# Attention weighted-sum stage rewritten: plain fp32 probabilities and values, normalisation moved from GpSimd to VectorE, engine loops reordered

A Trainium2 kernel in raw Bass, reviewed for correctness before it was run.

## The reference

~~~python
import jax, jax.numpy as jnp
from jax import lax
import numpy as np
D_MODEL = 1024
BATCH = 1
SEQ = 1024
DEPTH = 1
DEC_BATCH = 1
DEC_SEQ = 512
PAST_LEN = 128
ATTN_WIDTH = D_MODEL // 2
CONV_WIDTH = D_MODEL - ATTN_WIDTH
HEAD_DIM = 64
N_HEADS = ATTN_WIDTH // HEAD_DIM
N_KV_HEADS = 2
KV_GROUP = N_HEADS // N_KV_HEADS
KV_WIDTH = N_KV_HEADS * HEAD_DIM
IN_WIDTH = ATTN_WIDTH + 2 * KV_WIDTH + 2 * CONV_WIDTH
CONV_K = 31
GRID_W = 64
ROPE_THETA = 10000.0
AXIS_DIM = HEAD_DIM // 2
Q_BLOCK = 128
N_EXPERTS = 16
EXPERT_FF = 2 * D_MODEL
CAPACITY_FACTOR = 2
EPS = 1e-6
kernel_name = "hymba_attn_conformer_ec_moe_encoder"
def rms_norm(x, g):
    xf = x.astype(jnp.float32)
    y = xf * lax.rsqrt(jnp.mean(xf * xf, axis=-1, keepdims=True) + EPS)
    return (y * g.astype(jnp.float32)).astype(x.dtype)
def layer_norm(x, g, b):
    xf = x.astype(jnp.float32)
    mu = jnp.mean(xf, axis=-1, keepdims=True)
    xc = xf - mu
    y = xc * lax.rsqrt(jnp.mean(xc * xc, axis=-1, keepdims=True) + EPS)
    return (y * g.astype(jnp.float32) + b.astype(jnp.float32)).astype(x.dtype)
def axial_rope(n_tokens):
    rows = n_tokens // GRID_W
    row = jnp.repeat(jnp.arange(rows, dtype=jnp.float32), GRID_W)
    col = jnp.tile(jnp.arange(GRID_W, dtype=jnp.float32), rows)
    inv_freq = ROPE_THETA ** (-jnp.arange(0, AXIS_DIM, 2, dtype=jnp.float32) / AXIS_DIM)
    ang = jnp.concatenate([row[:, None] * inv_freq, col[:, None] * inv_freq], axis=-1)
    return jnp.cos(ang), jnp.sin(ang)
def apply_rope(x, cos, sin):
    xf = x.astype(jnp.float32).reshape(x.shape[:-1] + (HEAD_DIM // 2, 2))
    x0, x1 = xf[..., 0], xf[..., 1]
    c = cos[None, :, None, :]
    s = sin[None, :, None, :]
    out = jnp.stack([x0 * c - x1 * s, x0 * s + x1 * c], axis=-1).reshape(x.shape)
    return out.astype(x.dtype)
def blocked_attention(q, k, v):
    B, S, H, Dh = q.shape
    nb = S // Q_BLOCK
    qb = q.reshape(B, nb, Q_BLOCK, N_KV_HEADS, KV_GROUP, Dh).transpose(1, 0, 2, 3, 4, 5)
    scale = HEAD_DIM ** -0.5
    def one_block(qblk):
        s = jnp.einsum('bqkgd,bskd->bkgqs', qblk, k, preferred_element_type=jnp.float32) * scale
        p = jax.nn.softmax(s, axis=-1)
        return jnp.einsum('bkgqs,bskd->bqkgd', p.astype(v.dtype), v)
    o = lax.map(one_block, qb)
    return o.transpose(1, 0, 2, 3, 4, 5).reshape(B, S, H * Dh)
def conformer_conv(cv, cg, dw_w, dw_b, ln_g, ln_b):
    u = cv * jax.nn.sigmoid(cg)
    u = lax.conv_general_dilated(
        u, dw_w[:, None, :].astype(u.dtype), window_strides=(1,),
        padding=[(CONV_K // 2, CONV_K // 2)],
        dimension_numbers=('NWC', 'WIO', 'NWC'),
        feature_group_count=CONV_WIDTH) + dw_b.astype(u.dtype)
    u = layer_norm(u, ln_g, ln_b)
    return jax.nn.silu(u)
def expert_choice_ffn(h, w_router, w_gate, w_up, w_down):
    B, S, D = h.shape
    n = B * S
    cap = CAPACITY_FACTOR * n // N_EXPERTS
    hf = h.reshape(n, D)
    logits = jnp.einsum('nd,de->en', hf, w_router, preferred_element_type=jnp.float32)
    aff = jax.nn.softmax(logits, axis=0)
    gate, idx = lax.top_k(aff, cap)
    xg = hf[idx]
    a = jnp.einsum('ecd,edf->ecf', xg, w_gate)
    b = jnp.einsum('ecd,edf->ecf', xg, w_up)
    out = jnp.einsum('ecf,efd->ecd', jax.nn.silu(a) * b, w_down) * gate[..., None].astype(h.dtype)
    y = jnp.zeros_like(hf).at[idx.reshape(-1)].add(out.reshape(-1, D))
    return y.reshape(B, S, D)
def encoder_layer(x, cos, sin, attn_norm_g, w_in, q_norm_g, k_norm_g, conv_dw_w, conv_dw_b,
                  conv_ln_g, conv_ln_b, attn_out_g, conv_out_g, w_out, ffn_norm_g,
                  w_router, w_gate, w_up, w_down):
    B, S, _ = x.shape
    h = rms_norm(x, attn_norm_g)
    proj = h @ w_in
    q, k, v, cv, cg = jnp.split(proj, [ATTN_WIDTH, ATTN_WIDTH + KV_WIDTH, ATTN_WIDTH + 2 * KV_WIDTH,
                                       ATTN_WIDTH + 2 * KV_WIDTH + CONV_WIDTH], axis=-1)
    q = q.reshape(B, S, N_HEADS, HEAD_DIM)
    k = k.reshape(B, S, N_KV_HEADS, HEAD_DIM)
    v = v.reshape(B, S, N_KV_HEADS, HEAD_DIM)
    q = apply_rope(rms_norm(q, q_norm_g), cos, sin)
    k = apply_rope(rms_norm(k, k_norm_g), cos, sin)
    attn = blocked_attention(q, k, v)
    conv = conformer_conv(cv, cg, conv_dw_w, conv_dw_b, conv_ln_g, conv_ln_b)
    mixed = jnp.concatenate([rms_norm(attn, attn_out_g), rms_norm(conv, conv_out_g)], axis=-1)
    x = x + mixed @ w_out
    x = x + expert_choice_ffn(rms_norm(x, ffn_norm_g), w_router, w_gate, w_up, w_down)
    return x
def encoder_trunk(x, attn_norm_g, w_in, q_norm_g, k_norm_g, conv_dw_w, conv_dw_b, conv_ln_g,
                  conv_ln_b, attn_out_g, conv_out_g, w_out, ffn_norm_g, w_router, w_gate, w_up, w_down):
    cos, sin = axial_rope(x.shape[1])
    for l in range(DEPTH):
        x = encoder_layer(x, cos, sin, attn_norm_g[l], w_in[l], q_norm_g[l], k_norm_g[l],
                          conv_dw_w[l], conv_dw_b[l], conv_ln_g[l], conv_ln_b[l],
                          attn_out_g[l], conv_out_g[l], w_out[l], ffn_norm_g[l],
                          w_router[l], w_gate[l], w_up[l], w_down[l])
    return x
def setup_inputs(seed: int = 0) -> dict:
    key = jax.random.key(seed)
    ks = jax.random.split(key, 20)
    f32 = jnp.float32
    def nrm(k, shape, scale):
        return jax.random.normal(k, shape, f32) * scale
    def gain(k, shape):
        return 1.0 + 0.02 * jax.random.normal(k, shape, f32)
    return {
        "x_prompt": nrm(ks[0], (BATCH, SEQ, D_MODEL), 1.0),
        "x_sample": nrm(ks[1], (DEC_BATCH, DEC_SEQ, D_MODEL), 1.0),
        "attn_norm_g": gain(ks[2], (DEPTH, D_MODEL)),
        "w_in": nrm(ks[3], (DEPTH, D_MODEL, IN_WIDTH), D_MODEL ** -0.5),
        "q_norm_g": gain(ks[4], (DEPTH, HEAD_DIM)),
        "k_norm_g": gain(ks[5], (DEPTH, HEAD_DIM)),
        "conv_dw_w": nrm(ks[6], (DEPTH, CONV_K, CONV_WIDTH), CONV_K ** -0.5),
        "conv_dw_b": nrm(ks[7], (DEPTH, CONV_WIDTH), 0.02),
        "conv_ln_g": gain(ks[8], (DEPTH, CONV_WIDTH)),
        "conv_ln_b": nrm(ks[9], (DEPTH, CONV_WIDTH), 0.02),
        "attn_out_g": gain(ks[10], (DEPTH, ATTN_WIDTH)),
        "conv_out_g": gain(ks[11], (DEPTH, CONV_WIDTH)),
        "w_out": nrm(ks[12], (DEPTH, D_MODEL, D_MODEL), D_MODEL ** -0.5),
        "ffn_norm_g": gain(ks[13], (DEPTH, D_MODEL)),
        "w_router": nrm(ks[14], (DEPTH, D_MODEL, N_EXPERTS), D_MODEL ** -0.5),
        "w_gate": nrm(ks[15], (DEPTH, N_EXPERTS, D_MODEL, EXPERT_FF), D_MODEL ** -0.5),
        "w_up": nrm(ks[16], (DEPTH, N_EXPERTS, D_MODEL, EXPERT_FF), D_MODEL ** -0.5),
        "w_down": nrm(ks[17], (DEPTH, N_EXPERTS, EXPERT_FF, D_MODEL), EXPERT_FF ** -0.5),
    }
def reference(x_prompt, x_sample, attn_norm_g, w_in, q_norm_g, k_norm_g, conv_dw_w, conv_dw_b,
              conv_ln_g, conv_ln_b, attn_out_g, conv_out_g, w_out, ffn_norm_g, w_router,
              w_gate, w_up, w_down):
    y_prompt = encoder_trunk(x_prompt, attn_norm_g, w_in, q_norm_g, k_norm_g, conv_dw_w, conv_dw_b,
                             conv_ln_g, conv_ln_b, attn_out_g, conv_out_g, w_out, ffn_norm_g,
                             w_router, w_gate, w_up, w_down)
    y_sample = encoder_trunk(x_sample, attn_norm_g, w_in, q_norm_g, k_norm_g, conv_dw_w, conv_dw_b,
                             conv_ln_g, conv_ln_b, attn_out_g, conv_out_g, w_out, ffn_norm_g,
                             w_router, w_gate, w_up, w_down)
    return (y_prompt, y_sample)
_drawn_inputs = setup_inputs
def setup_inputs(seed=0):
    import zlib
    import numpy as np
    out = dict(_drawn_inputs(seed))
    spreads = {}
    factors = {'q_norm_g': 4.269,
     'k_norm_g': 3.853,
     'conv_ln_g': 4.043,
     'conv_ln_b': 4.695,
     'attn_out_g': 4.389,
     'conv_out_g': 4.23,
     'ffn_norm_g': 4.272}
    for name, (base, spread) in spreads.items():
        noise = np.random.default_rng([zlib.crc32(name.encode()), seed]).standard_normal(out[name].shape)
        drawn = base * np.exp(spread * noise) if base else spread * noise
        out[name] = __import__('jax').numpy.asarray(drawn.astype(out[name].dtype))
    for name, factor in factors.items():
        out[name] = (out[name] * factor).astype(out[name].dtype)
    return out
~~~

## The kernel before

This version passed the check below.

Parts that the change does not touch are left out, as marked.

~~~python
from contextlib import ExitStack
import concourse.bass as bass
from concourse import mybir
import numpy as np
F32 = mybir.dt.float32
F32R = mybir.dt.float32r
U32 = mybir.dt.uint32
ALU = mybir.AluOpType
ACT = mybir.ActivationFunctionType
AX_X = mybir.AxisListType.X
P = 128
D = 1024
KD = D // P
N_PROMPT, N_SAMPLE = 1024, 512
TILES = (N_PROMPT + N_SAMPLE) // P
HD = 64
NH, NKV = 8, 2
AW = NH * HD
CW = D - AW
NC_CONV = CW // P
CONV_K = 31
PAD = CONV_K // 2
ROT_TILES = N_PROMPT // P
EPS = 1e-6
NE = 16
FF = 2 * D
CAP_P, CAP_S = 2 * N_PROMPT // NE, 2 * N_SAMPLE // NE
CAP = CAP_P + CAP_S
GROUPS = [(0, N_PROMPT // P, N_PROMPT, 0), (N_PROMPT // P, N_SAMPLE // P, N_SAMPLE, N_PROMPT + 2 * PAD)]
SLOT = N_PROMPT + N_SAMPLE + 4 * PAD
CHUNKS = 7
CCOLS = 256
SEL_ROWS = 48
SAMPLE_ROW = 32
COL_NORM, COL_TAP, COL_BIAS = 0, KD, KD + NC_CONV * CONV_K
COLS = COL_BIAS + NC_CONV
ROW_Q, ROW_K, ROW_LNG, ROW_LNB, ROW_MIX, ROW_FFN = 0, 2 * HD, 4 * HD, 4 * HD + CW, 4 * HD + 2 * CW, 4 * HD + 2 * CW + D
ROWS = ROW_FFN + D
EC = 24
CH = 2048
RAW_SLOTS, SPLIT_SLOTS = 4, 3
PAIRS = 8
TURN = 8
def encoder_layer_kernel(nc, x_prompt, x_sample, w_in, w_out, w_router, w_gate, w_up, w_down,
                         cols, rows, rotary, ident_in, y_prompt, y_sample):
    h_rows = nc.dram_tensor("h_rows", [N_PROMPT + N_SAMPLE, D], F32).ap()
# ... lines 47 to 58 left out
    with ExitStack() as ctx:
        def sem(name):
            return ctx.enter_context(nc.semaphore(name))
        def in_region(stack, name, shape, dt):
            return stack.enter_context(nc.sbuf_tensor(name, shape, dt))
        psum = ctx.enter_context(nc.psum_tensor("psum", [P, 8, 512], F32))
# ... lines 65 to 73 left out
        gates = in_region(ctx, "gates", [P, SEL_ROWS], F32)
        rows_p = in_region(ctx, "rows_p", [P, NE], U32)
        rows_s = in_region(ctx, "rows_s", [CAP_S, NE], U32)
        rows_sg = in_region(ctx, "rows_sg", [CAP_S, NE], U32)
        with ExitStack() as region:
            k_tok = in_region(region, "k_tok", [P, TILES, NKV * HD], F32)
            val = in_region(region, "val", [P, TILES, NKV, 2 * HD], F32R)
            with ExitStack() as ra:
                hT_hi = in_region(ra, "hT_hi", [P, KD, N_PROMPT], F32R)
                hT_lo = in_region(ra, "hT_lo", [P, KD, N_PROMPT], F32R)
                wi_raw = in_region(ra, "wi_raw", [P, 2, KD // 2, CCOLS], F32)
                wi_hi = in_region(ra, "wi_hi", [P, 2, KD, CCOLS], F32R)
                wi_lo = in_region(ra, "wi_lo", [P, 2, KD, CCOLS], F32R)
# ... lines 87 to 94 left out
            rot_src = tok[:, 0:2, :].rearrange("p a b -> p (a b)").rearrange("p (x t d) -> p x t d", x=2, d=HD)
            rope_gain = tok[:, 2, 0:4 * HD]
            with ExitStack() as rb:
                q_st = in_region(rb, "q_st", [P, NH, TILES * P], F32R)
                k_st = in_region(rb, "k_st", [P, NKV, 2, TILES * P], F32R)
                probs = in_region(rb, "probs", [P, 2, N_PROMPT], F32)
                pT_hi = in_region(rb, "pT_hi", [P, 2, N_PROMPT], F32R)
                pT_lo = in_region(rb, "pT_lo", [P, 2, N_PROMPT], F32R)
                q_split = in_region(rb, "q_split", [P, NH, 2 * HD], F32)
                k_split = in_region(rb, "k_split", [P, NKV, 2, 2 * HD], F32)
                smx = in_region(rb, "smx", [P, 3, TILES * NH], F32)
                osum = in_region(rb, "osum", [P, 2, HD], F32)
        with ExitStack() as rc:
            wo_hi = in_region(rc, "wo_hi", [P, KD, D], F32R)
            wo_lo = in_region(rc, "wo_lo", [P, KD, D], F32R)
            rowp = in_region(rc, "rowp", [P, ROWS - ROW_LNG], F32)
            wo_raw = in_region(rc, "wo_raw", [P, 2, D], F32)
            wr_sb = in_region(rc, "wr_sb", [P, KD, NE], F32)
# ... lines 113 to 150 left out
        xT = sem("xT"); hT_h = sem("hT_h"); hT_l = sem("hT_l")
        wi_in = [sem(f"wi_in{i}") for i in range(2)]
        wi_h = sem("wi_h"); wi_l = sem("wi_l")
        pr_glu = sem("pr_glu"); glu_sig = sem("glu_sig"); glu_u = sem("glu_u")
        pr_tok = sem("pr_tok"); t_sq = sem("t_sq"); t_ssq = sem("t_ssq"); t_var = sem("t_var"); t_std = sem("t_std")
        t_rstd = sem("t_rstd"); t_norm = sem("t_norm"); rope_a = sem("rope_a"); rope_b = sem("rope_b"); rope_c = sem("rope_c")
        v_hi = sem("v_hi"); v_lo = sem("v_lo"); conv_tap = sem("conv_tap")
        qk_hi = sem("qk_hi"); qk_lo = sem("qk_lo"); qk_T = sem("qk_T"); q_st_ok = sem("q_st_ok"); k_st_ok = sem("k_st_ok")
        scored = sem("scored"); s_max = sem("s_max"); s_exp = sem("s_exp"); pT = sem("pT"); pT_h = sem("pT_h"); pT_l = sem("pT_l")
        pv = sem("pv"); o_rec = sem("o_rec"); o_sum = sem("o_sum"); attn_ok = sem("attn_ok")
        wo_in = [sem(f"wo_in{i}") for i in range(2)]
        wo_h = sem("wo_h"); wo_l = sem("wo_l"); rows_in = sem("rows_in")
        cT = sem("cT"); c_bn = sem("c_bn"); c_var = sem("c_var"); c_std = sem("c_std"); c_rstd = sem("c_rstd")
        c_cen = sem("c_cen"); c_ln = sem("c_ln"); c_act = sem("c_act"); m_sq = sem("m_sq"); m_var = sem("m_var"); m_std = sem("m_std")
        m_rstd = sem("m_rstd"); m_ok = sem("m_ok"); mT = sem("mT"); mT_h = sem("mT_h"); mT_l = sem("mT_l"); proj = sem("proj")
        xr_in = [sem(f"xr_in{i}") for i in range(2)]
# ... lines 167 to 177 left out
        GLU_BLOCKS = [(g, c, b) for g in range(2) for c in range(NC_CONV) for b in range(GROUPS[g][2] // 512)]
        glu_no = {key: n for n, key in enumerate(GLU_BLOCKS)}
        glu_by = [sum(k[0] < g for k in GLU_BLOCKS) for g in range(3)]
        TOK_STEPS = [(g, c, t) for g in range(2) for c in range(3) for t in range(GROUPS[g][0], GROUPS[g][0] + GROUPS[g][1])]
        tok_no = {key: n for n, key in enumerate(TOK_STEPS)}
        tok_by = [sum(k[0] < g for k in TOK_STEPS) for g in range(3)]
        UNITS = [(g, h, t) for g in range(2) for h in range(NH) for t in range(GROUPS[g][0], GROUPS[g][0] + GROUPS[g][1])]
        HALVES = [GROUPS[g][2] // 512 for g, _, _ in UNITS]
        half_no = [sum(HALVES[:n]) for n in range(len(UNITS) + 1)]
        TAPS = NC_CONV * CONV_K
        NU = len(UNITS)
        def glu_bank(n):
            return 4 + 2 * (n % 2)
        def tok_bank(n):
            return 4 + n % 4
        def flat(banks):
            return banks.rearrange("p a b -> p (a b)")
        def wi_multiplied(eng, n):
            g, c = n // CHUNKS, n % CHUNKS
            if c < NC_CONV:
                eng.wait_ge(pr_glu, glu_no[g, c, GROUPS[g][2] // 512 - 1] + 1)
            else:
                eng.wait_ge(pr_tok, tok_no[g, c - NC_CONV, GROUPS[g][0] + GROUPS[g][1] - 1] + 1)
        def y_stored(eng):
            for i in range(2):
# ... lines 203 to 206 left out
        def _(sp):
# ... lines 208 to 213 left out
            def load_wi(g, c):
                n = CHUNKS * g + c
                for hf in range(2):
                    ks = slice(hf * KD // 2, (hf + 1) * KD // 2)
                    if n >= 1:
                        sp.wait_ge(wi_l, 2 * (n - 1) + hf + 1)
                    if c < NC_CONV:
                        c0, c1 = AW + 2 * NKV * HD + c * P, AW + 2 * NKV * HD + CW + c * P
                    else:
                        c0 = (c - NC_CONV) * CCOLS
                        c1 = c0 + P
                    sp.dma_start(wi_raw[:, hf, :, 0:P], wi[:, ks, c0:c0 + P]).then_inc(wi_in[hf], 16)
                    sp.dma_start(wi_raw[:, hf, :, P:CCOLS], wi[:, ks, c1:c1 + P]).then_inc(wi_in[hf], 16)
            load_x(0)
            load_x(1)
# ... lines 229 to 237 left out
            for c in range(CHUNKS):
                load_wi(1, c)
            sp.wait_ge(attn_ok, NU)
            sp.dma_start(rowp[:, :], rows[0, ROW_LNG:ROWS].partition_broadcast(P)).then_inc(rows_in, 16)
            sp.dma_start(wr_sb[:, :, :], wr).then_inc(rows_in, 16)
# ... lines 243 to 278 left out
        def _(pool):
# ... lines 280 to 282 left out
            for x in range(2):
                for which, dst in ((0, rot_c), (1, rot_s)):
                    gain = rope_gain[:, (2 * x + which) * HD:(2 * x + which + 1) * HD]
                    pool.tensor_tensor(dst[:, x, :, :], rot_src[:, which, :, :],
                                       gain.unsqueeze(1).broadcast_to([P, ROT_TILES, HD]), ALU.mult).then_inc(rot_ready, 1)
            pool.wait_ge(rot_ready, 4)
            for tab in (rot_c, rot_s):
                pool.tensor_scalar(tab[:, 0, :, :], tab[:, 0, :, :], float(HD) ** -0.5, None, ALU.mult).then_inc(rot_ready, 1)
            pool.wait_ge(rot_ready, 6)
            for n, (g, c, t) in enumerate(TOK_STEPS):
# ... lines 293 to 304 left out
                pool.tensor_tensor(turn[:, :, :, 0], pair[:, :, :, 1], s_pairs[:, :, :, 0], ALU.mult)
                pool.tensor_tensor(turn[:, :, :, 1], pair[:, :, :, 0], s_pairs[:, :, :, 1], ALU.mult).then_inc(rope_a, 1)
                pool.wait_ge(rope_a, n + 1)
                pool.tensor_tensor(src, src, by_head(rot_c), ALU.mult).then_inc(rope_b, 1)
                pool.wait_ge(rope_b, n + 1)
                pool.tensor_tensor(dst, qn[:, n % 2, 0:w], q_turn[:, 0:w], ALU.add).then_inc(rope_c, 1)
            pool.wait_ge(qk_lo, 3 * TILES)
            for u, (g, h, t) in enumerate(UNITS):
                pool.wait_ge(o_sum, u + 1)
                pool.tensor_scalar(tok[:, t, h * HD:(h + 1) * HD], osum[:, u % 2, :],
                                   smx[:, 2, u:u + 1], None, ALU.mult).then_inc(attn_ok, 1)
            pool.wait_ge(sel_ok, 4)
            y_stored(pool)
            def gather(e):
                pool.tensor_copy(cur_p[:, :], rows_p[:, bass.ds(e, 1)]).then_inc(cur_ok, 1)
                pool.tensor_copy(cur_sg[:, :], rows_sg[:, bass.ds(e, 1)]).then_inc(cur_ok, 1)
                pool.wait_ge(cur_ok, 2 * e + 2)
# ... lines 322 to 326 left out
            def scatter(e):
# ... lines 328 to 332 left out
                pool.indirect_dma_start(y_prompt[0], bass.IndirectOffsetOnAxis(ap=put_p[:, :], axis=0), o_p[:, :], None,
                                        compute_op=ALU.add).then_inc(added, 16)
                pool.indirect_dma_start(y_sample[0], bass.IndirectOffsetOnAxis(ap=put_s[:, :], axis=0), o_s[:, :], None,
                                        compute_op=ALU.add).then_inc(added, 16)
                pool.wait_ge(added, 32 * e + 32)
                pool.sem_inc(put_free, 1)
# ... lines 339 to 346 left out
        def _(act):
# ... lines 348 to 359 left out
            def split_wi(g, c):
# ... lines 361 to 363 left out
                for hf in range(2):
                    act.wait_ge(wi_in[hf], 32 * (n + 1))
                    for k in range(KD // 2):
                        kk = hf * KD // 2 + k
# ... lines 368 to 370 left out
            for g in range(2):
# ... lines 372 to 388 left out
                for c in range(3):
                    if c + 1 < 3:
                        split_wi(g, NC_CONV + c + 1)
                    for t in range(t0, t0 + nt):
                        n = tok_no[g, c, t]
                        bank = tok_bank(n)
                        w = CCOLS if c < 2 else NKV * HD
                        act.wait_ge(pr_tok, n + 1)
                        if n >= 1:
                            act.wait_ge(t_ssq, n)
                        act.activation(sq[:, 0:w], psum[:, bank, 0:w], ACT.Square).then_inc(t_sq, 1)
                        if c == 2:
                            act.copy(val[:, t, :, 0:HD],
                                     psum[:, bank, w:CCOLS].rearrange("p (h d) -> p h d", h=NKV)).then_inc(v_hi, 1)
                        act.wait_ge(t_var, n + 1)
                        act.activation(hstat[:, n % 2, 1, 0:w // HD], hstat[:, n % 2, 0, 0:w // HD], ACT.Sqrt).then_inc(t_std, 1)
            act.wait_ge(rope_c, len(TOK_STEPS))
            wi_multiplied(act, 2 * CHUNKS - 1)
            for t in range(TILES):
                if t >= 1:
                    act.wait_ge(qk_T, t)
                act.copy(q_split[:, :, 0:HD].bitcast(F32R), tok[:, t, :].rearrange("p (h d) -> p h d", h=NH)).then_inc(qk_hi, 1)
                kt = k_tok[:, t, :].rearrange("p (h d) -> p h d", h=NKV)
                act.copy(k_split[:, :, 0, 0:HD].bitcast(F32R), kt).then_inc(qk_hi, 1)
                act.copy(k_split[:, :, 0, HD:2 * HD].bitcast(F32R), kt).then_inc(qk_hi, 1)
                act.wait_ge(qk_T, t + 1)
                act.copy(q_st[:, :, t * P:(t + 1) * P],
                         psum[:, 0:2, :].rearrange("p a (h b) -> p (a h) b", h=4)).then_inc(q_st_ok, 1)
            def exp_unit(u):
                n = GROUPS[UNITS[u][0]][2]
                act.wait_ge(s_max, u + 1)
                if u >= 2:
                    act.wait_ge(pT, half_no[u - 1])
                act.activation(probs[:, u % 2, 0:n], flat(psum[:, 2 * (u % 2):2 * (u % 2) + 2, :])[:, 0:n], ACT.Exp,
                               bias=smx[:, 0, u:u + 1], accum_out=smx[:, 1, u:u + 1]).then_inc(s_exp, 1)
            exp_unit(0)
            for u in range(NU):
                if u + 1 < NU:
                    exp_unit(u + 1)
                if u >= 2:
                    act.wait_ge(pv, u - 1)
                for hf in range(HALVES[u]):
                    m = half_no[u] + hf
                    act.wait_ge(pT, m + 1)
                    act.copy(pT_hi[:, u % 2, hf * 512:(hf + 1) * 512], psum[:, 4 + m % 3, :]).then_inc(pT_h, 1)
            act.wait_ge(pv, NU)
            act.wait_ge(attn_ok, NU)
            for k in range(KD):
                act.wait_ge(wo_in[k % 2], 16 * (k // 2 + 1))
                act.copy(wo_hi[:, k, :], wo_raw[:, k % 2, :]).then_inc(wo_h, 1)
            for s in range(TILES + 4):
                if s < TILES:
# ... lines 441 to 449 left out
                    act.activation(junk[:, 0:CW], cs[:, :], ACT.Square, accum_out=stat[:, s, 7:8]).then_inc(m_sq, 1)
                    act.activation(junk[:, CW:D], tok[:, s, :], ACT.Square, accum_out=stat[:, s, 6:7]).then_inc(m_sq, 1)
                    act.wait_ge(m_var, s + 1)
                    act.activation(stat[:, s, 10:12], stat[:, s, 8:10], ACT.Sqrt).then_inc(m_std, 1)
                if 0 <= s - 1 < TILES:
                    t = s - 1
                    act.wait_ge(mT, t + 1)
                    if t >= 2:
                        act.wait_ge(proj, t - 1)
                    act.copy(mT_hi[:, t % 2, :], flat(psum[:, 1:3, :])).then_inc(mT_h, 1)
                if 0 <= s - 4 < TILES:
                    t = s - 4
# ... lines 462 to 475 left out
                if 0 <= s - 3 < TILES:
                    t = s - 3
                    act.wait_ge(h2_T, t + 1)
                    if t >= 1:
                        act.wait_ge(logit, t)
                    act.copy(h2T[:, :], flat(psum[:, 5:7, :])).then_inc(h2T_ok, 1)
            def hi_chunk(e, j, first=False):
                act.wait_ge(raw_in[j % RAW_SLOTS], e * (EC // RAW_SLOTS * 16) + (j // RAW_SLOTS + 1) * 16)
                if not first:
                    act.wait_ge(e_used, e * EC + (j - SPLIT_SLOTS + 1))
                act.copy(w_hi[:, j % SPLIT_SLOTS, :], raw[:, j % RAW_SLOTS, :]).then_inc(e_hi, 1)
            def low_columns(e, c):
                m = c // 2
                act.wait_ge(e_used, e * EC + (c + 1))
                if c % 2 == 0:
                    act.wait_ge(g_sum, e * PAIRS + m)
                    act.copy(low_g[:, :, :], psum[:, 0:2, CAP:2 * CAP]).then_inc(g_low, 1)
                else:
                    act.wait_ge(u_sum, e * PAIRS + m)
                    act.copy(low_u[:, :, :], psum[:, 2:4, CAP:2 * CAP]).then_inc(u_low, 1)
            def gate_act(e, m):
                act.wait_ge(g_sum, e * PAIRS + (m + 1))
                act.activation(gsum[:, :, :], gsum[:, :, :], ACT.Silu).then_inc(g_act, 1)
            def hid_high(e, m):
                act.wait_ge(h_mul, e * PAIRS + (m + 1))
                act.copy(hid_st[:, 2 * m:2 * m + 2, 0:CAP], hid[:, :, :]).then_inc(h_hi, 1)
            def gathered_high(e):
                act.wait_ge(xg_T, e + 1)
# ... lines 504 to 547 left out
        def _(dve):
            conv_done = [0]
            def conv_run(n):
                for w in range(conv_done[0], min(conv_done[0] + n, 2 * TAPS)):
# ... lines 552 to 556 left out
                    if k == 0:
# ... lines 558 to 560 left out
                        dve.tensor_scalar(out, u, tap, colp[:, COL_BIAS + c:COL_BIAS + c + 1], ALU.mult, ALU.add
                                          ).then_inc(conv_tap, 1)
                    else:
                        dve.wait_ge(conv_tap, w)
                        dve.scalar_tensor_tensor(out=out, in0=u, scalar=tap, in1=out, op0=ALU.mult, op1=ALU.add
                                                 ).then_inc(conv_tap, 1)
                    conv_done[0] = w + 1
            dve.wait_ge(consts_in, 32)
            dve.wait_ge(pads_zero, 1)
            def norm_x(t):
                dve.wait_ge(x_sq, t + 1)
                dve.tensor_scalar(stat[:, t, 1:2], stat[:, t, 0:1], 1.0 / D, EPS, ALU.mult, ALU.add).then_inc(x_var, 1)
                dve.wait_ge(x_std, t + 1)
                dve.reciprocal(stat[:, t, 3:4], stat[:, t, 2:3]).then_inc(x_rstd, 1)
                dve.wait_ge(x_rstd, t + 1)
                dve.tensor_scalar(xin[:, t % 2, :], xin[:, t % 2, :], stat[:, t, 3:4], None, ALU.mult).then_inc(x_norm, 1)
            def split_x(g, t):
                i = t - GROUPS[g][0]
                dve.wait_ge(hT_h, t + 1)
                dve.tensor_tensor(hT_lo[:, :, i * P:(i + 1) * P],
                                  psum[:, 0:2, :].rearrange("p a (k b) -> p (a k) b", k=4),
                                  hT_hi[:, :, i * P:(i + 1) * P].bitcast(F32), ALU.subtract).then_inc(hT_l, 1)
            def split_wi(g, c):
                n = CHUNKS * g + c
                for hf in range(2):
                    dve.wait_ge(wi_h, 2 * n + hf + 1)
                    for k in range(KD // 2):
                        kk = hf * KD // 2 + k
# ... lines 589 to 593 left out
            for g in range(2):
# ... lines 595 to 601 left out
                for c in range(NC_CONV):
                    split_wi(g, c + 1)
                    for b in range(T // 512):
                        n = glu_no[g, c, b]
                        dve.wait_ge(glu_sig, n + 1)
                        dve.tensor_tensor(conv[:, c + 1, base + PAD + b * 512:base + PAD + (b + 1) * 512],
                                          psum[:, glu_bank(n), :], sig_a[:, :], ALU.mult).then_inc(glu_u, 1)
                        if c >= 1 or g == 1:
                            conv_run(6)
                for c in range(3):
                    if c + 1 < 3:
                        split_wi(g, NC_CONV + c + 1)
                    for t in range(t0, t0 + nt):
# ... lines 615 to 621 left out
                        dve.wait_ge(t_ssq, n + 1)
                        dve.tensor_scalar(hs[:, 0, :], hs[:, 2, :], 1.0 / HD, EPS, ALU.mult, ALU.add).then_inc(t_var, 1)
                        conv_run(1)
                        dve.wait_ge(t_std, n + 1)
                        dve.reciprocal(hs[:, 2, :], hs[:, 1, :]).then_inc(t_rstd, 1)
                        dve.wait_ge(t_rstd, n + 1)
                        if n >= 2:
                            dve.wait_ge(rope_c, n - 1)
                        dve.tensor_tensor(qn[:, n % 2, 0:w].rearrange("p (h d) -> p h d", h=heads),
                                          psum[:, tok_bank(n), 0:w].rearrange("p (h d) -> p h d", h=heads),
                                          hs[:, 2, :].unsqueeze(2).broadcast_to([P, heads, HD]), ALU.mult).then_inc(t_norm, 1)
                        if c == 2:
                            dve.wait_ge(v_hi, t + 1)
                            dve.tensor_tensor(val[:, t, :, HD:2 * HD],
                                              psum[:, tok_bank(n), w:CCOLS].rearrange("p (h d) -> p h d", h=NKV),
                                              val[:, t, :, 0:HD].bitcast(F32), ALU.subtract).then_inc(v_lo, 1)
            for t in range(TILES):
                conv_run(1)
                dve.wait_ge(qk_hi, 3 * t + 3)
                dve.tensor_tensor(q_split[:, :, HD:2 * HD].bitcast(F32R), tok[:, t, :].rearrange("p (h d) -> p h d", h=NH),
                                  q_split[:, :, 0:HD], ALU.subtract).then_inc(qk_lo, 1)
                kt = k_tok[:, t, :].rearrange("p (h d) -> p h d", h=NKV)
                for hf in range(2):
                    dve.tensor_tensor(k_split[:, :, 1, hf * HD:(hf + 1) * HD].bitcast(F32R), kt,
                                      k_split[:, :, 0, 0:HD], ALU.subtract).then_inc(qk_lo, 1)
                dve.wait_ge(qk_T, t + 1)
                dve.tensor_copy(k_st[:, :, :, t * P:(t + 1) * P],
                                psum[:, 2, :].rearrange("p (h x b) -> p h x b", h=NKV, x=2)).then_inc(k_st_ok, 1)
            def max_unit(u):
                n = GROUPS[UNITS[u][0]][2]
                dve.wait_ge(scored, u + 1)
                dve.tensor_reduce(smx[:, 0, u:u + 1], flat(psum[:, 2 * (u % 2):2 * (u % 2) + 2, :])[:, 0:n],
                                  AX_X, ALU.max, negate=True).then_inc(s_max, 1)
            def rows_unit(u):
                dve.wait_ge(pv, u + 1)
                dve.wait_ge(s_exp, u + 1)
                dve.reciprocal(smx[:, 2, u:u + 1], smx[:, 1, u:u + 1])
                if u >= 2:
                    dve.wait_ge(attn_ok, u - 1)
                dve.tensor_reduce(osum[:, u % 2, :], psum[:, 7, 0:2 * HD].rearrange("p (x d) -> p d x", x=2),
                                  AX_X, ALU.add).then_inc(o_sum, 1)
            max_unit(0)
            for u in range(NU):
                if u + 1 < NU:
                    max_unit(u + 1)
                if u >= 2:
                    rows_unit(u - 2)
                for hf in range(HALVES[u]):
                    m = half_no[u] + hf
                    dve.wait_ge(pT_h, m + 1)
                    dve.tensor_tensor(pT_lo[:, u % 2, hf * 512:(hf + 1) * 512], psum[:, 4 + m % 3, :],
                                      pT_hi[:, u % 2, hf * 512:(hf + 1) * 512].bitcast(F32), ALU.subtract).then_inc(pT_l, 1)
                conv_run(2)
            rows_unit(NU - 2)
            rows_unit(NU - 1)
            conv_run(2 * TAPS)
            dve.wait_ge(attn_ok, NU)
            dve.memset(affp[:, :, :], 0.0).then_inc(affp_zero, 1)
            for k in range(KD):
# ... lines 681 to 687 left out
            for s in range(TILES + 4):
                if s < TILES:
# ... lines 690 to 693 left out
                    dve.wait_ge(c_bn, 2 * s + 2)
                    dve.tensor_scalar(stat[:, s, 4:5], bst[:, 7:8], EPS, None, ALU.add).then_inc(c_var, 1)
                    if s >= 1:
                        dve.wait_ge(c_act, s)
                    dve.scalar_tensor_tensor(out=cn[:, :], in0=psum[:, 0, :], scalar=bst[:, 6:7], in1=lng,
                                             op0=ALU.subtract, op1=ALU.mult).then_inc(c_cen, 1)
                    dve.wait_ge(c_std, s + 1)
                    dve.reciprocal(stat[:, s, 5:6], stat[:, s, 5:6]).then_inc(c_rstd, 1)
                    dve.wait_ge(c_rstd, s + 1)
                    dve.wait_ge(c_cen, s + 1)
                    dve.scalar_tensor_tensor(out=cn[:, :], in0=cn[:, :], scalar=stat[:, s, 5:6], in1=lnb,
                                             op0=ALU.mult, op1=ALU.add).then_inc(c_ln, 1)
                    dve.wait_ge(m_sq, 2 * s + 2)
                    dve.tensor_scalar(stat[:, s, 8:10], stat[:, s, 6:8], 1.0 / AW, EPS, ALU.mult, ALU.add).then_inc(m_var, 1)
                    dve.wait_ge(m_std, s + 1)
                    dve.reciprocal(stat[:, s, 12:14], stat[:, s, 10:12]).then_inc(m_rstd, 1)
                    dve.wait_ge(m_rstd, s + 1)
                    if s >= 1:
                        dve.wait_ge(mT, s)
                    dve.scalar_tensor_tensor(out=mix[:, 0:AW], in0=tok[:, s, :], scalar=stat[:, s, 12:13],
                                             in1=mix_gain[:, 0:AW], op0=ALU.mult, op1=ALU.mult).then_inc(m_ok, 1)
                    dve.scalar_tensor_tensor(out=mix[:, AW:D], in0=cs[:, :], scalar=stat[:, s, 13:14],
                                             in1=mix_gain[:, AW:D], op0=ALU.mult, op1=ALU.mult).then_inc(m_ok, 1)
                if 0 <= s - 1 < TILES:
                    t = s - 1
                    dve.wait_ge(mT_h, t + 1)
                    dve.tensor_tensor(mT_lo[:, t % 2, :], flat(psum[:, 1:3, :]), mT_hi[:, t % 2, :].bitcast(F32),
                                      ALU.subtract).then_inc(mT_l, 1)
                if 0 <= s - 4 < TILES:
                    t = s - 4
                    dve.wait_ge(logit, t + 1)
                    dve.tensor_reduce(stat[:, t, 14:15], psum[:, 7, 0:NE], AX_X, ALU.max, negate=True).then_inc(l_max, 1)
                    dve.wait_ge(l_exp, t + 1)
                    dve.reciprocal(stat[:, t, 15:16], stat[:, t, 15:16]).then_inc(l_rec, 1)
                    dve.wait_ge(l_rec, t + 1)
                    if t >= 1:
# ... lines 730 to 732 left out
                    place = affp[:, 0, 0:NE] if t < ROT_TILES else affp[:, 1, SAMPLE_ROW:SEL_ROWS]
                    dve.tensor_scalar(place, e16[:, :], stat[:, t, 15:16], None, ALU.mult).then_inc(a_ok, 1)
                if 0 <= s - 2 < TILES:
                    t = s - 2
                    dve.wait_ge(proj, t + 1)
                    dve.wait_ge(xr_in[t % 2], 16 * (t // 2 + 1))
                    if t >= 2:
                        dve.wait_ge(y_out[t % 2], 16 * (t // 2))
                        dve.wait_ge(f_sq, t - 1)
                    dve.tensor_tensor(x1[:, t % 2, :], flat(psum[:, 3:5, :]), xres[:, t % 2, :], ALU.add).then_inc(x1_ok, 1)
                    dve.wait_ge(f_sq, t + 1)
                    dve.tensor_scalar(stat[:, t, 1:2], stat[:, t, 0:1], 1.0 / D, EPS, ALU.mult, ALU.add).then_inc(f_var, 1)
                    dve.wait_ge(f_std, t + 1)
                    dve.reciprocal(stat[:, t, 3:4], stat[:, t, 2:3]).then_inc(f_rstd, 1)
                    dve.wait_ge(f_rstd, t + 1)
                    if t >= 2:
# ... lines 749 to 796 left out
            def hid_low(e, m):
                dve.wait_ge(h_hi, e * PAIRS + (m + 1))
                st = hid_st[:, 2 * m:2 * m + 2, :]
                dve.tensor_tensor(st[:, :, CAP:CAP + CAP_S], hid[:, :, CAP_P:CAP], st[:, :, CAP_P:CAP].bitcast(F32),
                                  ALU.subtract).then_inc(h_lo, 1)
                dve.tensor_tensor(st[:, :, CAP + CAP_S:2 * CAP], hid[:, :, 0:CAP_P], st[:, :, 0:CAP_P].bitcast(F32),
                                  ALU.subtract).then_inc(h_lo, 1)
            def gathered_low(e):
                dve.wait_ge(xg_h, e + 1)
                halves = xgT[:, :, :].rearrange("p (a b) c -> p a b c", a=4)
                dve.tensor_tensor(halves[:, :, :, CAP:2 * CAP], psum[:, 0:4, 0:2 * CAP].rearrange("p a (b c) -> p a b c", b=2),
                                  halves[:, :, :, 0:CAP].bitcast(F32), ALU.subtract).then_inc(xg_l, 1)
            def out_add(e):
                dve.wait_ge(o_low, e + 1)
                dve.wait_ge(put_free, e + 1)
                dve.tensor_tensor(o_s[:, :], flat(psum[0:CAP_S, 6:8, :]), out_lo[:, :], ALU.add).then_inc(o_add, 1)
            def gates_of(e):
                dve.wait_ge(o_ok, 2 * e + 1)
# ... lines 815 to 845 left out
        def _(pe):
# ... lines 847 to 851 left out
            for g in range(2):
# ... lines 853 to 862 left out
                for c in range(NC_CONV):
                    ch = CHUNKS * g + c
                    ws = ch % 2
                    pe.wait_ge(wi_l, 2 * ch + 2)
                    for b in range(T // 512):
                        n = glu_no[g, c, b]
                        if n - glu_by[g] < 2 and g == 1:
                            pe.wait_ge(t_norm, tok_by[1])
                            pe.wait_ge(v_lo, GROUPS[0][1])
                        if n >= 2:
                            pe.wait_ge(glu_u, n - 1)
                        for half in range(2):
                            for k in range(KD):
                                ws_k = (wi_hi[:, ws, k, half * P:(half + 1) * P], wi_lo[:, ws, k, half * P:(half + 1) * P])
                                last = product3(psum[:, glu_bank(n) + half, :], *ws_k,
# ... lines 878 to 880 left out
                for c in range(3):
# ... lines 882 to 884 left out
                    for t in range(t0, t0 + nt):
                        n, i = tok_no[g, c, t], t - t0
                        if n - tok_by[g] < 4:
                            pe.wait_ge(glu_u, glu_by[g + 1])
                        else:
                            pe.wait_ge(t_norm, n - 3)
                            if c == 2 and i >= 4:
                                pe.wait_ge(v_lo, t - 3)
                        for k in range(KD):
                            last = product3(psum[:, tok_bank(n), 0:CCOLS],
                                            hT_hi[:, k, i * P:(i + 1) * P], hT_lo[:, k, i * P:(i + 1) * P],
                                            wi_hi[:, ws, k, :], wi_lo[:, ws, k, :], k == 0, k == KD - 1)
                        last.then_inc(pr_tok, 1)
            for t in range(TILES):
                pe.wait_ge(qk_lo, 3 * t + 3)
                if t:
                    pe.wait_ge(q_st_ok, t)
# ... lines 902 to 905 left out
                    for x in range(2):
                        last = pe.transpose(psum[:, 2, (2 * h + x) * P:(2 * h + x + 1) * P], k_split[:, h, x, :], ident[:, :])
                last.then_inc(qk_T, 1)
            pe.wait_ge(q_st_ok, TILES)
            pe.wait_ge(k_st_ok, TILES)
            pe.wait_ge(t_norm, len(TOK_STEPS))
            pe.wait_ge(v_lo, TILES)
            def scores(u):
                g, h, t = UNITS[u]
                key0 = GROUPS[g][0] * P
                if u >= 2:
                    pe.wait_ge(s_exp, u - 1)
                for hf in range(HALVES[u]):
                    for x in range(2):
                        last = pe.matmul(psum[:, 2 * (u % 2) + hf, :], q_st[:, h, t * P:(t + 1) * P],
                                         k_st[:, h // (NH // NKV), x, key0 + hf * 512:key0 + (hf + 1) * 512],
                                         start=(x == 0), stop=(x == 1))
                last.then_inc(scored, 1)
            def transposes(u):
                pe.wait_ge(s_exp, u + 1)
                for hf in range(HALVES[u]):
                    m = half_no[u] + hf
                    if m >= 3:
                        pe.wait_ge(pT_l, m - 2)
                    for i in range(4):
                        last = pe.transpose(psum[:, 4 + m % 3, i * P:(i + 1) * P],
                                            probs[:, u % 2, (4 * hf + i) * P:(4 * hf + i + 1) * P], ident[:, :])
                    last.then_inc(pT, 1)
            def weighted(u):
                g, h, t = UNITS[u]
                pe.wait_ge(pT_l, half_no[u + 1])
                if u:
                    pe.wait_ge(o_sum, u)
                nk = 4 * HALVES[u]
                for i in range(nk):
                    v = val[:, GROUPS[g][0] + i, h // (NH // NKV), :]
                    pe.matmul(psum[:, 7, 0:2 * HD], pT_hi[:, u % 2, i * P:(i + 1) * P], v,
                              start=(i == 0), stop=False, skip_group_check=True)
                    last = pe.matmul(psum[:, 7, 0:HD], pT_lo[:, u % 2, i * P:(i + 1) * P], v[:, 0:HD],
                                     start=False, stop=(i == nk - 1), skip_group_check=True)
                last.then_inc(pv, 1)
            scores(0)
            for u in range(NU):
                if u + 1 < NU:
                    scores(u + 1)
                transposes(u)
                if u:
                    weighted(u - 1)
            weighted(NU - 1)
            pe.wait_ge(s_exp, NU)
            pe.wait_ge(o_sum, NU)
            pe.wait_ge(wo_l, KD)
            pe.wait_ge(rows_in, 32)
            for s in range(TILES + 4):
                if s < TILES:
                    g = 0 if s < ROT_TILES else 1
                    col = GROUPS[g][3] + PAD + (s - GROUPS[g][0]) * P
                    pe.wait_ge(conv_tap, TAPS * (g + 1))
                    if s:
                        pe.wait_ge(c_cen, s)
# ... lines 966 to 1080 left out
def kernel(**inputs):
# ... lines 1082 to 1101 left out
    for name, v in ins.items():
        v = np.ascontiguousarray(v)
        arrays[f"in_{name}_dram"] = v
        args.append(nc.dram_tensor(f"in_{name}_dram", v.shape, mybir.dt.from_np(v.dtype), kind="ExternalInput").ap())
    outs = [(1, N_PROMPT, D), (1, N_SAMPLE, D)]
    for i, shape in enumerate(outs):
        args.append(nc.dram_tensor(f"out_{i}_dram", shape, F32, kind="ExternalOutput").ap())
# ... lines 1109 to 1112 left out
~~~

## The change

The probability-times-value product stops splitting both operands into high and low float32r parts and uses one fp32 matmul per key tile, covering both kv heads' 128 value columns. ScalarE alone evacuates the transposed probabilities and the values, so the VectorE residual subtractions and half of the buffers disappear. VectorE then normalises the wanted 64 columns straight from PSUM into `tok`, which removes `osum` and the GpSimd step. The ScalarE and VectorE loops are reordered, and the convolution taps are re-spread into the freed VectorE time.

~~~diff
--- before.py
+++ after.py
@@ -76,9 +76,9 @@
         rows_s = in_region(ctx, "rows_s", [CAP_S, NE], U32)
         rows_sg = in_region(ctx, "rows_sg", [CAP_S, NE], U32)
         with ExitStack() as region:
             k_tok = in_region(region, "k_tok", [P, TILES, NKV * HD], F32)
-            val = in_region(region, "val", [P, TILES, NKV, 2 * HD], F32R)
+            val = in_region(region, "val", [P, TILES, NKV * HD], F32)
             with ExitStack() as ra:
                 hT_hi = in_region(ra, "hT_hi", [P, KD, N_PROMPT], F32R)
                 hT_lo = in_region(ra, "hT_lo", [P, KD, N_PROMPT], F32R)
                 wi_raw = in_region(ra, "wi_raw", [P, 2, KD // 2, CCOLS], F32)
@@ -97,14 +97,12 @@
             with ExitStack() as rb:
                 q_st = in_region(rb, "q_st", [P, NH, TILES * P], F32R)
                 k_st = in_region(rb, "k_st", [P, NKV, 2, TILES * P], F32R)
                 probs = in_region(rb, "probs", [P, 2, N_PROMPT], F32)
-                pT_hi = in_region(rb, "pT_hi", [P, 2, N_PROMPT], F32R)
-                pT_lo = in_region(rb, "pT_lo", [P, 2, N_PROMPT], F32R)
+                probs_T = in_region(rb, "probs_T", [P, 2, N_PROMPT], F32)
                 q_split = in_region(rb, "q_split", [P, NH, 2 * HD], F32)
                 k_split = in_region(rb, "k_split", [P, NKV, 2, 2 * HD], F32)
                 smx = in_region(rb, "smx", [P, 3, TILES * NH], F32)
-                osum = in_region(rb, "osum", [P, 2, HD], F32)
         with ExitStack() as rc:
             wo_hi = in_region(rc, "wo_hi", [P, KD, D], F32R)
             wo_lo = in_region(rc, "wo_lo", [P, KD, D], F32R)
             rowp = in_region(rc, "rowp", [P, ROWS - ROW_LNG], F32)
@@ -153,12 +151,12 @@
         wi_h = sem("wi_h"); wi_l = sem("wi_l")
         pr_glu = sem("pr_glu"); glu_sig = sem("glu_sig"); glu_u = sem("glu_u")
         pr_tok = sem("pr_tok"); t_sq = sem("t_sq"); t_ssq = sem("t_ssq"); t_var = sem("t_var"); t_std = sem("t_std")
         t_rstd = sem("t_rstd"); t_norm = sem("t_norm"); rope_a = sem("rope_a"); rope_b = sem("rope_b"); rope_c = sem("rope_c")
-        v_hi = sem("v_hi"); v_lo = sem("v_lo"); conv_tap = sem("conv_tap")
+        v_ok = sem("v_ok"); conv_tap = sem("conv_tap")
         qk_hi = sem("qk_hi"); qk_lo = sem("qk_lo"); qk_T = sem("qk_T"); q_st_ok = sem("q_st_ok"); k_st_ok = sem("k_st_ok")
-        scored = sem("scored"); s_max = sem("s_max"); s_exp = sem("s_exp"); pT = sem("pT"); pT_h = sem("pT_h"); pT_l = sem("pT_l")
-        pv = sem("pv"); o_rec = sem("o_rec"); o_sum = sem("o_sum"); attn_ok = sem("attn_ok")
+        scored = sem("scored"); s_max = sem("s_max"); s_exp = sem("s_exp"); pT = sem("pT"); pT_ok = sem("pT_ok")
+        pv = sem("pv"); o_rec = sem("o_rec"); attn_ok = sem("attn_ok")
         wo_in = [sem(f"wo_in{i}") for i in range(2)]
         wo_h = sem("wo_h"); wo_l = sem("wo_l"); rows_in = sem("rows_in")
         cT = sem("cT"); c_bn = sem("c_bn"); c_var = sem("c_var"); c_std = sem("c_std"); c_rstd = sem("c_rstd")
         c_cen = sem("c_cen"); c_ln = sem("c_ln"); c_act = sem("c_act"); m_sq = sem("m_sq"); m_var = sem("m_var"); m_std = sem("m_std")
@@ -307,13 +305,8 @@
                 pool.wait_ge(rope_a, n + 1)
                 pool.tensor_tensor(src, src, by_head(rot_c), ALU.mult).then_inc(rope_b, 1)
                 pool.wait_ge(rope_b, n + 1)
                 pool.tensor_tensor(dst, qn[:, n % 2, 0:w], q_turn[:, 0:w], ALU.add).then_inc(rope_c, 1)
-            pool.wait_ge(qk_lo, 3 * TILES)
-            for u, (g, h, t) in enumerate(UNITS):
-                pool.wait_ge(o_sum, u + 1)
-                pool.tensor_scalar(tok[:, t, h * HD:(h + 1) * HD], osum[:, u % 2, :],
-                                   smx[:, 2, u:u + 1], None, ALU.mult).then_inc(attn_ok, 1)
             pool.wait_ge(sel_ok, 4)
             y_stored(pool)
             def gather(e):
                 pool.tensor_copy(cur_p[:, :], rows_p[:, bass.ds(e, 1)]).then_inc(cur_ok, 1)
@@ -397,10 +390,9 @@
                         if n >= 1:
                             act.wait_ge(t_ssq, n)
                         act.activation(sq[:, 0:w], psum[:, bank, 0:w], ACT.Square).then_inc(t_sq, 1)
                         if c == 2:
-                            act.copy(val[:, t, :, 0:HD],
-                                     psum[:, bank, w:CCOLS].rearrange("p (h d) -> p h d", h=NKV)).then_inc(v_hi, 1)
+                            act.copy(val[:, t, :], psum[:, bank, w:CCOLS]).then_inc(v_ok, 1)
                         act.wait_ge(t_var, n + 1)
                         act.activation(hstat[:, n % 2, 1, 0:w // HD], hstat[:, n % 2, 0, 0:w // HD], ACT.Sqrt).then_inc(t_std, 1)
             act.wait_ge(rope_c, len(TOK_STEPS))
             wi_multiplied(act, 2 * CHUNKS - 1)
@@ -422,16 +414,16 @@
                 act.activation(probs[:, u % 2, 0:n], flat(psum[:, 2 * (u % 2):2 * (u % 2) + 2, :])[:, 0:n], ACT.Exp,
                                bias=smx[:, 0, u:u + 1], accum_out=smx[:, 1, u:u + 1]).then_inc(s_exp, 1)
             exp_unit(0)
             for u in range(NU):
-                if u + 1 < NU:
-                    exp_unit(u + 1)
                 if u >= 2:
                     act.wait_ge(pv, u - 1)
                 for hf in range(HALVES[u]):
                     m = half_no[u] + hf
                     act.wait_ge(pT, m + 1)
-                    act.copy(pT_hi[:, u % 2, hf * 512:(hf + 1) * 512], psum[:, 4 + m % 3, :]).then_inc(pT_h, 1)
+                    act.copy(probs_T[:, u % 2, hf * 512:(hf + 1) * 512], psum[:, 4 + m % 3, :]).then_inc(pT_ok, 1)
+                if u + 1 < NU:
+                    exp_unit(u + 1)
             act.wait_ge(pv, NU)
             act.wait_ge(attn_ok, NU)
             for k in range(KD):
                 act.wait_ge(wo_in[k % 2], 16 * (k // 2 + 1))
@@ -629,13 +621,8 @@
                             dve.wait_ge(rope_c, n - 1)
                         dve.tensor_tensor(qn[:, n % 2, 0:w].rearrange("p (h d) -> p h d", h=heads),
                                           psum[:, tok_bank(n), 0:w].rearrange("p (h d) -> p h d", h=heads),
                                           hs[:, 2, :].unsqueeze(2).broadcast_to([P, heads, HD]), ALU.mult).then_inc(t_norm, 1)
-                        if c == 2:
-                            dve.wait_ge(v_hi, t + 1)
-                            dve.tensor_tensor(val[:, t, :, HD:2 * HD],
-                                              psum[:, tok_bank(n), w:CCOLS].rearrange("p (h d) -> p h d", h=NKV),
-                                              val[:, t, :, 0:HD].bitcast(F32), ALU.subtract).then_inc(v_lo, 1)
             for t in range(TILES):
                 conv_run(1)
                 dve.wait_ge(qk_hi, 3 * t + 3)
                 dve.tensor_tensor(q_split[:, :, HD:2 * HD].bitcast(F32R), tok[:, t, :].rearrange("p (h d) -> p h d", h=NH),
@@ -652,27 +639,23 @@
                 dve.wait_ge(scored, u + 1)
                 dve.tensor_reduce(smx[:, 0, u:u + 1], flat(psum[:, 2 * (u % 2):2 * (u % 2) + 2, :])[:, 0:n],
                                   AX_X, ALU.max, negate=True).then_inc(s_max, 1)
             def rows_unit(u):
+                g, h, t = UNITS[u]
+                kv = h // (NH // NKV)
+                dve.wait_ge(s_exp, u + 1)
+                dve.reciprocal(smx[:, 2, u:u + 1], smx[:, 1, u:u + 1]).then_inc(o_rec, 1)
+                dve.wait_ge(o_rec, u + 1)
                 dve.wait_ge(pv, u + 1)
-                dve.wait_ge(s_exp, u + 1)
-                dve.reciprocal(smx[:, 2, u:u + 1], smx[:, 1, u:u + 1])
-                if u >= 2:
-                    dve.wait_ge(attn_ok, u - 1)
-                dve.tensor_reduce(osum[:, u % 2, :], psum[:, 7, 0:2 * HD].rearrange("p (x d) -> p d x", x=2),
-                                  AX_X, ALU.add).then_inc(o_sum, 1)
+                dve.tensor_scalar(tok[:, t, h * HD:(h + 1) * HD], psum[:, 7, kv * HD:(kv + 1) * HD],
+                                  smx[:, 2, u:u + 1], None, ALU.mult).then_inc(attn_ok, 1)
             max_unit(0)
             for u in range(NU):
+                if u >= 2:
+                    rows_unit(u - 2)
                 if u + 1 < NU:
                     max_unit(u + 1)
-                if u >= 2:
-                    rows_unit(u - 2)
-                for hf in range(HALVES[u]):
-                    m = half_no[u] + hf
-                    dve.wait_ge(pT_h, m + 1)
-                    dve.tensor_tensor(pT_lo[:, u % 2, hf * 512:(hf + 1) * 512], psum[:, 4 + m % 3, :],
-                                      pT_hi[:, u % 2, hf * 512:(hf + 1) * 512].bitcast(F32), ALU.subtract).then_inc(pT_l, 1)
-                conv_run(2)
+                conv_run((3 if conv_done[0] >= TAPS else 2 - u % 2) if HALVES[u] == 2 else 1)
             rows_unit(NU - 2)
             rows_unit(NU - 1)
             conv_run(2 * TAPS)
             dve.wait_ge(attn_ok, NU)
@@ -867,9 +850,9 @@
                     for b in range(T // 512):
                         n = glu_no[g, c, b]
                         if n - glu_by[g] < 2 and g == 1:
                             pe.wait_ge(t_norm, tok_by[1])
-                            pe.wait_ge(v_lo, GROUPS[0][1])
+                            pe.wait_ge(v_ok, GROUPS[0][1])
                         if n >= 2:
                             pe.wait_ge(glu_u, n - 1)
                         for half in range(2):
                             for k in range(KD):
@@ -888,9 +871,9 @@
                             pe.wait_ge(glu_u, glu_by[g + 1])
                         else:
                             pe.wait_ge(t_norm, n - 3)
                             if c == 2 and i >= 4:
-                                pe.wait_ge(v_lo, t - 3)
+                                pe.wait_ge(v_ok, t - 3)
                         for k in range(KD):
                             last = product3(psum[:, tok_bank(n), 0:CCOLS],
                                             hT_hi[:, k, i * P:(i + 1) * P], hT_lo[:, k, i * P:(i + 1) * P],
                                             wi_hi[:, ws, k, :], wi_lo[:, ws, k, :], k == 0, k == KD - 1)
@@ -908,9 +891,9 @@
                 last.then_inc(qk_T, 1)
             pe.wait_ge(q_st_ok, TILES)
             pe.wait_ge(k_st_ok, TILES)
             pe.wait_ge(t_norm, len(TOK_STEPS))
-            pe.wait_ge(v_lo, TILES)
+            pe.wait_ge(v_ok, TILES)
             def scores(u):
                 g, h, t = UNITS[u]
                 key0 = GROUPS[g][0] * P
                 if u >= 2:
@@ -925,25 +908,22 @@
                 pe.wait_ge(s_exp, u + 1)
                 for hf in range(HALVES[u]):
                     m = half_no[u] + hf
                     if m >= 3:
-                        pe.wait_ge(pT_l, m - 2)
+                        pe.wait_ge(pT_ok, m - 2)
                     for i in range(4):
                         last = pe.transpose(psum[:, 4 + m % 3, i * P:(i + 1) * P],
                                             probs[:, u % 2, (4 * hf + i) * P:(4 * hf + i + 1) * P], ident[:, :])
                     last.then_inc(pT, 1)
             def weighted(u):
                 g, h, t = UNITS[u]
-                pe.wait_ge(pT_l, half_no[u + 1])
+                pe.wait_ge(pT_ok, half_no[u + 1])
                 if u:
-                    pe.wait_ge(o_sum, u)
+                    pe.wait_ge(attn_ok, u)
                 nk = 4 * HALVES[u]
                 for i in range(nk):
-                    v = val[:, GROUPS[g][0] + i, h // (NH // NKV), :]
-                    pe.matmul(psum[:, 7, 0:2 * HD], pT_hi[:, u % 2, i * P:(i + 1) * P], v,
-                              start=(i == 0), stop=False, skip_group_check=True)
-                    last = pe.matmul(psum[:, 7, 0:HD], pT_lo[:, u % 2, i * P:(i + 1) * P], v[:, 0:HD],
-                                     start=False, stop=(i == nk - 1), skip_group_check=True)
+                    last = pe.matmul(psum[:, 7, 0:NKV * HD], probs_T[:, u % 2, i * P:(i + 1) * P],
+                                     val[:, GROUPS[g][0] + i, :], start=(i == 0), stop=(i == nk - 1))
                 last.then_inc(pv, 1)
             scores(0)
             for u in range(NU):
                 if u + 1 < NU:
@@ -952,9 +932,9 @@
                 if u:
                     weighted(u - 1)
             weighted(NU - 1)
             pe.wait_ge(s_exp, NU)
-            pe.wait_ge(o_sum, NU)
+            pe.wait_ge(attn_ok, NU)
             pe.wait_ge(wo_l, KD)
             pe.wait_ge(rows_in, 32)
             for s in range(TILES + 4):
                 if s < TILES:
~~~

## The check

The check is the build for the chip, then a run in the instruction-level simulator with its race detector on. The run must end, and the outputs must be finite and agree with the reference within bounds. The ways it can end:

A. it passes
B. a data race: two accesses to the same memory (SBUF, PSUM or DRAM) that nothing orders, a PSUM bank conflict among them
C. a semaphore race: a wait that different increments can meet, or an increment or clear that is not ordered with a wait and can change what the wait sees
D. deadlock or hang: instructions wait on each other for ever, whether the build finds the cycle, the simulator stops, or the run times out
E. NaN or inf turns up in an output or on the way
F. wrong values: finite, but they differ from the reference by more than the check allows
G. a read of memory that was never written or still holds another tile's data, or an access out of bounds
H. the build refuses the kernel: no space, an operand or instruction that the hardware rules do not allow, or a check of the builder such as low-precision accumulation
I. the chip stops the program with an error

## The review, before the run

**Circular waits.** The loop orders changed, so this comes first.
- At step u, PE runs `scores(u+1)` (`s_exp >= u`), `transposes(u)` (`s_exp >= u+1`), then `weighted(u-1)` (`pT_ok >= half_no[u]`, `attn_ok >= u-1`).
- ACT step u waits for `pv >= u-1`, copies unit u, then runs `exp_unit(u+1)`. The exp that `transposes(u)` needs is therefore issued at ACT step u-1.
- DVE step u runs `rows_unit(u-2)`, which needs `weighted(u-2)` from PE step u-1. It then runs `max_unit(u+1)`, which needs `scores(u+1)` from PE step u.
- `weighted(u-1)` needs `rows_unit(u-2)`, which needs only `weighted(u-2)`. Every edge goes back to earlier work.
- Start: `exp_unit(1)` follows the unit 0 copies, whose transposes need only `exp_unit(0)`.
- Change of group: unit 64 has m=128 and waits for `pT_ok >= 126`, which steps up to 63 supply.

**Bank 7.** PE writes it in `weighted(u)` and DVE reads it after `pv >= u+1`. The overwrite waits at `pe.wait_ge(attn_ok, u)`, and `attn_ok` is now posted by the reading instruction itself. The first use follows `t_norm` 36 and `v_ok` 12. `start=(i == 0)` opens one group of 128 columns, with no second group in the bank.

**Banks 4 to 6.** ACT is the only reader. Reuse waits for `pT_ok >= m-2`, which is the copy of half m-3.

**Projection banks.** PE used to wait for `v_lo`. It now needs both the DVE `t_norm` read and the ACT copy, and it waits for both `t_norm` and `v_ok`. For i >= 4, `v_ok >= t-3` covers tile t-4. ACT and DVE do not collide, because the ACT copy precedes the Sqrt that posts `t_std`, and DVE waits for that before its PSUM read.

**SBUF buffers.**
- `probs_T[u % 2]` is rewritten after `pv >= u-1`, so `weighted(u-2)` has finished.
- `probs` is rewritten after `pT >= half_no[u]` for unit u+1, so `transposes(u-1)` has finished.
- `smx[:, 2, u]` is written and read by DVE with `o_rec` between. VectorE does not make its own read-after-write safe, so the wait is needed, and it is present.
- `tok` is now written by DVE without the GpSimd wait on `qk_lo`. DVE has already waited for every `qk_hi` and `qk_T`, which covers the ACT and DVE reads and the GpSimd writes through `rope_c`.

**Moved addresses.** `val` falls from 12 to 6 KiB, which shifts both inner regions equally. Inside `rb`, `q_split` moves from offset 96 to 88 KiB and now lies over `wi_lo` slot 0. ACT writes it after `wi_multiplied(act, 2 * CHUNKS - 1)`, and PE order covers chunk 12 as well. The visible `rc` writes wait for `attn_ok` 96. By then PE, ACT and the GpSimd rope work are finished.

**Counts.** `v_ok` 12, `pT_ok` 128+32=160, `o_rec` 96 and `attn_ok` 96 each have one incrementing engine. Before attention 36+24+24+12+12=108 taps are done. The new rate only moves taps around, and `conv_run(2 * TAPS)` finishes all 248.

**Layout and numerics.** For c=2 the chunk is k in 0:128 and v in 128:256, so `val` holds kv-major columns and `kv * HD` selects the right half. Key tile i matches `probs_T[..., i*P]`. Both matmul operands are plain fp32 and the widths fit one bank. The product drops fewer terms than the split did, though a tiny change could still flip a router tie.

**Least trusted.** The omitted `rc` allocations and loads deserve the least trust, since they share addresses with regions that have moved. A leftover use of a deleted semaphore in omitted code would also stop the build. Nothing visible suggests either.

Chances: A 88%, B 4%, C 1%, D 1%, E 0.5%, F 2.5%, G 1%, H 1.5%, I 0.5%.

Forecast: A.

## The result

The version passed the check.

## Why

The version passed, and the version before it passed too. No run is shown with any single line removed, so what each line prevents below comes from reading and is marked "not run".

**Bank 7.** This single accumulator carries the most risk. PE writes it in `weighted(u)`, and DVE reads it in `rows_unit(u)` after `dve.wait_ge(pv, u + 1)`. PE may overwrite it only after `pe.wait_ge(attn_ok, u)`, and `attn_ok` is now posted by the instruction that reads the bank.

Nothing else in the loop gives this order. `weighted(u)` runs in PE step u+1. The exp it depends on came after `max_unit(u+1)` in DVE step u, which proves only that `rows_unit(u-2)` has been passed. With a wait for `u - 1`, PE could start unit u while DVE reads unit u-1 (not run).

**The reciprocal.** `smx[:, 2, u:u + 1]` is written by one VectorE instruction and used as a per-partition scalar by a later one. `.then_inc(o_rec, 1)` and `dve.wait_ge(o_rec, u + 1)` stand between them. In the old code GpSimd read the value after `o_sum`, so moving the multiply to VectorE created a same-engine dependency. The Trainium skill's "VectorE: DVE Perf Modes" reports stale reads in this pattern when there is no semaphore. Without the pair, the read would be unordered (not run).

**Two loop orders.** DVE now runs `rows_unit(u - 2)` before `max_unit(u + 1)`, and ACT runs its copies before `exp_unit(u + 1)`.
- `rows_unit(u-2)` waits for `weighted(u-2)`, which is in PE step u-1.
- That product waits for ACT's step u-2 copies and for `rows_unit(u-3)` in DVE step u-1.
- `transposes(u)` waits for `exp_unit(u)`, issued in ACT step u-1 after copies that wait for `weighted(u-3)` and `transposes(u-1)`, both earlier in PE order.

Every wait points back to earlier work, so no cycle forms.

**Waits with slack.** If each engine finishes its instructions in order, some waits are also implied by other chains (not run without them).
- In the projection, ACT's value copy precedes the Sqrt that posts `t_std`. DVE waits for `t_std` before the instruction that posts `t_norm`, so `t_norm` already implies `v_ok`.
- `act.wait_ge(pv, u - 1)` is implied by `pT`, because PE runs `weighted(u-2)` before `transposes(u)`.
- The `pT_ok >= m - 2` wait is implied for every unit, since half m-3 belongs to unit u-1 or earlier. `transposes(u)` waits for `exp_unit(u)`, which ACT runs after all copies of unit u-1.

**The output buffer.** `tok` lost the GpSimd wait on `qk_lo`. DVE has already waited for all 36 `qk_hi` and all 12 `qk_T`, and each `qk_T` follows the `qk_lo` of its tile. All earlier reads of `tok` are therefore over.

**Counts.** `o_rec` and `attn_ok` reach 96, `pT_ok` reaches 128 + 32 = 160, and `v_ok` reaches 12. Each has one incrementing engine. The GpSimd loop had to go: it named the deleted `o_sum` and `osum`, so leaving it unchanged would have stopped the build (not run).

Taps stand at 36 + 24 + 24 + 12 + 12 = 108 when attention starts. They pass 124 at u = 10 and reach 248 at u = 51. The last `conv_run(2 * TAPS)` then has nothing left to issue.

**Layout.** Both heads' values occupy 128 columns, and `kv * HD` picks the wanted 64. A wrong `kv` would give finite but wrong values (not run).

**Not settled.** The pass does not say how close the outputs came to the bounds or how near any router choice was to flipping. It does not show the omitted allocations one by one. It does not show whether the change made the kernel faster.

## On a chip

The Trainium skill's "PSUM — Partial Sum Buffer" says the hardware does not arbitrate two engines in one bank and quadrant, so on a chip the bank 7 hand-over rests on `pv` and `attn_ok` alone, as the code has them. How the chip's rounding of the plain fp32 product would affect the router's choice of rows is settled by nothing shown.

## The review in hindsight

The forecast was right. The deciding steps were tracing the three engine loops, two of them reordered, step by step and finding only backward edges, and pairing the bank 7 overwrite with `pe.wait_ge(attn_ok, u)`, "now posted by the reading instruction itself". It also noticed that moving the multiply to VectorE made `o_rec` necessary.

One claim leaves part of its ground unsaid. "Inside `rb`, `q_split` moves from offset 96 to 88 KiB and now lies over `wi_lo` slot 0" has correct sums within each region. The overlap also needs `ra` and `rb` to start at the same address, as both do behind `val`. The ordering that makes the overlap harmless, `wi_multiplied(act, 2 * CHUNKS - 1)`, holds for either slot, so the conclusion stands.

"The product drops fewer terms than the split did" was likewise asserted rather than worked out. The old code omitted the low-by-low product. The pass shows that the new result is within the bounds, not that it is closer.

The review could have added that several waits it checked, such as `v_ok` in the projection and `pv` before the ACT copy, are implied by other chains. That would have marked `attn_ok` in `weighted` as a wait with no backup.

## What to carry to other kernels

When a step moves from one engine to another, recheck each value it used: a dependency that crossed engines may become a same-engine read-after-write on VectorE, which still needs a wait or an explicit drain. When a buffer's reader changes, post the release from the instruction that now reads it, and look for any other chain that would imply the same order. A single-buffered PSUM accumulator whose release has no second chain deserves the first and closest count.
